# A change to a kernel

A Trainium2 kernel in raw Bass. Each change is traced through the code before it is run; then its result is given, and at the end why.

## The inputs

From the reference program:

~~~python
D_MODEL = 1024
BATCH = 1
SEQ = 128
DEPTH = 2
DEC_BATCH = 1
DEC_SEQ = 256
PAST_LEN = 128
GRID_W = 64
N_EVEN = (DEPTH + 1) // 2
N_ODD = DEPTH // 2
EPS = 1e-6
Q_BLOCK = 128
ROPE_THETA = 10000.0
SSD_HEADS = 16
SSD_HEADDIM = 64
SSD_INNER = SSD_HEADS * SSD_HEADDIM
SSD_GROUPS = 2
SSD_STATE = 64
SSD_CONV = 3
SSD_CHUNK = 128
SSD_CONV_DIM = SSD_INNER + 2 * SSD_GROUPS * SSD_STATE
MLA_HEADS = 8
MLA_Q_LORA = 256
MLA_KV_LORA = 128
MLA_NOPE = 64
MLA_ROPE = 32
MLA_V = 64
MLA_QK = MLA_NOPE + MLA_ROPE
EVEN_SPLITS = (SSD_INNER,
               SSD_INNER + SSD_CONV_DIM,
               SSD_INNER + SSD_CONV_DIM + SSD_HEADS,
               SSD_INNER + SSD_CONV_DIM + SSD_HEADS + MLA_Q_LORA)
E_IN = EVEN_SPLITS[-1] + MLA_KV_LORA + MLA_ROPE
E_OUT = SSD_INNER + MLA_HEADS * MLA_V
GQA_HEADS = 16
GQA_KV_HEADS = 4
GQA_HEAD_DIM = 64
ODD_SPLITS = (GQA_HEADS * GQA_HEAD_DIM, (GQA_HEADS + GQA_KV_HEADS) * GQA_HEAD_DIM)
O_OUT = GQA_HEADS * GQA_HEAD_DIM
TOP_K = 2
~~~

The reference program's inputs, by name, type and shape:

~~~text
x_prompt: float32 [1, 128, 1024]
x_sample: float32 [1, 256, 1024]
c: float32 [1, 1024]
state_ssd_fwd: float32 [1, 1, 16, 64, 64]
state_ssd_bwd: float32 [1, 1, 16, 64, 64]
cache_mla_ckv: float32 [1, 1, 128, 128]
cache_mla_kpe: float32 [1, 1, 128, 32]
cache_gqa_k: float32 [1, 1, 128, 4, 64]
cache_gqa_v: float32 [1, 1, 128, 4, 64]
c_ctx: float32 [1024]
g_mix: float32 [2, 1024]
g_ffn: float32 [2, 1024]
w_ada: float32 [2, 1024, 6144]
b_ada: float32 [2, 6144]
w_router: float32 [1024, 16]
router_bias: float32 [16]
w_exp_gate: float32 [2, 16, 1024, 256]
w_exp_up: float32 [2, 16, 1024, 256]
w_exp_down: float32 [2, 16, 256, 1024]
w_in_even: float32 [1, 1024, 2736]
ssd_conv_w: float32 [1, 3, 1280]
ssd_conv_b: float32 [1, 1280]
ssd_a_log_fwd: float32 [1, 16]
ssd_a_log_bwd: float32 [1, 16]
ssd_dt_bias_fwd: float32 [1, 16]
ssd_dt_bias_bwd: float32 [1, 16]
ssd_d: float32 [1, 16]
ssd_norm: float32 [1, 1024]
mla_q_a_norm: float32 [1, 256]
mla_w_q_b: float32 [1, 256, 768]
mla_kv_a_norm: float32 [1, 128]
mla_w_kv_b: float32 [1, 128, 1024]
mla_q_norm: float32 [1, 96]
mla_k_norm: float32 [1, 96]
w_out_even: float32 [1, 1536, 1024]
w_in_odd: float32 [1, 1024, 1536]
gqa_q_norm: float32 [1, 64]
gqa_k_norm: float32 [1, 64]
w_out_odd: float32 [1, 1024, 1024]
~~~

## The kernel

This version passes the check below. Parts that the changes do not touch are left out, as marked.

~~~python
import math
from contextlib import ExitStack
import numpy as np
import concourse.bass as bass
from concourse import mybir
P = 128
D = 1024
DC = D // P
T = 384
NT = T // P
DEPTH = 2
EPS = 1e-6
HS, PS, NS = 16, 64, 64
HG = HS // 2
HM, NOPE, ROPE, VM = 8, 64, 32, 64
QM = NOPE + ROPE
HQ, HKV, HD = 16, 4, 64
NE, NG, GS, FE = 16, 4, 4, 256
# ... lines 19 to 21 left out
SLOT = 3072
RING = 8
# ... lines 24 to 31 left out
S_MOE1 = S_OUTO + N_OUTO
N_SLOTS = S_MOE1 + N_MOE
BIG = 1e30
SMALL = [("ident", P), ("ones", P), ("tri_f", P), ("tri_b", P), ("mask_f", P), ("mask_b", P),
         ("cos_e", 2 * ROPE), ("sin_e", 2 * ROPE), ("cos_o", 2 * HD), ("sin_o", 2 * HD),
         ("g_mix", DEPTH * DC), ("g_ffn", DEPTH * DC), ("b_ada", DEPTH * 48), ("conv_w", 3 * CONV_C), ("conv_b", CONV_C),
# ... lines 38 to 44 stand in the diff
    OFF[_n] = (_at, _w)
    _at += _w
N_SMALL = _at
def build(nc, small_d, x_d, w_d, y_d, stf_d, stb_d, ckv_d, kpe_d, gk_d, gv_d):
    f32 = mybir.dt.float32
    ALU = mybir.AluOpType
    ACT = mybir.ActivationFunctionType
    AX = mybir.AxisListType
    MUL, ADD, SUB, MAX, MIN, EQ = ALU.mult, ALU.add, ALU.subtract, ALU.max, ALU.min, ALU.is_equal
    ctx = ExitStack()
    with ctx:
        sb = lambda name, n: ctx.enter_context(nc.sbuf_tensor(name, [P, n], f32))
        sem = lambda name: ctx.enter_context(nc.semaphore(name))
        ring = ctx.enter_context(nc.sbuf_tensor("ring", [P, RING, SLOT], f32))
        xT = ctx.enter_context(nc.sbuf_tensor("xT", [P, DC, T], f32))
# ... lines 60 to 66 stand in the diff
        def sm(name):
            o, w = OFF[name]
            return small[:, o:o + w]
        ident, ones = sm("ident"), sm("ones")
        tri = [sm("tri_f"), sm("tri_b")]
        mask = [sm("mask_f"), sm("mask_b")]
        def region(base, *widths):
            out, at = [], base
            for w in widths:
                out.append(U[:, at:at + w])
                at += w
            assert at <= U_SIZE, at
            return out
        mod = [misc[:, 0:96], misc[:, 96:192]]
# ... lines 81 to 100 left out
        h0 = [sm("h0")[:, 0:512], sm("h0")[:, 512:1024]]
# ... lines 102 to 108 left out
        mkt, mot = region(TAIL, HM * QM, HM * VM)
        mss = e_sm[:, 864:872]
        lsq = hTt[:, 0:1152]
        lr = [mkT[:, 0:384], mkT[:, 384:768]]
        qkv, gkT, gPb, gPTb, oT, gkt, gsq, got, odd_sm = region(
            0, NT * 1536, HKV * 512, 768, 768, 3072, 512, 1024, 1024, 200)
        qkv3 = qkv.rearrange("p (t n) -> p t n", t=NT)
        gkT3 = gkT.rearrange("p (h n) -> p h n", h=HKV)
# ... lines 117 to 128 stand in the diff
            xtok_ready xtok_used xdt_ready g_ready seg_ready dec_ready s_ready diag_done xw_ready st_done
# ... lines 130 to 138 stand in the diff
            jobs.append((name, by))
        STEPS = [(2, False), (1, True), (2, True), (0, True)]
        STATES = [(1,), (0,), (), (0, 1)]
        def attention_jobs(kind, heads):
            units = [(t, h) for t in range(NT) for h in range(heads)]
            job((kind, "s", 0), "A")
            for u in range(len(units)):
                if u + 1 < len(units):
                    job((kind, "s", u + 1), "A")
                job((kind, "pT", u), "D")
# ... lines 149 to 151 left out
        for l in range(DEPTH):
# ... lines 153 to 194 left out
            else:
                for s in range(N_INO):
                    for t in range(NT):
                        job(("in", s, t), "A" if s % 2 else "D")
                for t in range(NT):
                    job(("gqT", t, 0), "A")
                    job(("gqT", t, 1), "A")
                    job(("gkT", t), "A")
                job(("gkT", 3), "A")
                attention_jobs("gqa", HQ)
            for c in range(DC):
# ... lines 206 to 213 stand in the diff
        emptied, _cnt = [], {"A": 0, "D": 0}
        for n, by in jobs:
            _cnt[by] += 1
            emptied.append((by, _cnt[by]))
        free_of = {"A": S["free_act"], "D": S["free_dve"]}
        bank = lambda j: ps[:, j % RB, :]
# ... lines 220 to 222 left out
        TILE = [slice(P * t, P * t + P) for t in range(NT)]
        SEG = [slice(0, P), slice(P, T)]
        block = ctx.enter_context(nc.Block())
        @block.sync
        def _(sp):
            def load(n, at, wait):
                if wait is not None:
                    sp.wait_ge(S["slot_used"], wait)
                sp.dma_start(ring[:, at, :], w_d[bass.ds(n, 1), :, :].rearrange("a p n -> p (a n)")).then_inc(slot_full[at], 16)
# ... lines 232 to 238 left out
            sp.wait_ge(S["x_new"], 4 * DC)
            sp.dma_start(y_d, xT[:, :, :]).then_inc(outs["y"], 16)
            for n in outs:
                sp.wait_ge(outs[n], 16)
        @block.tensor
        def _(pe):
            at = [0]
            def fill(*name):
                j = at[0]
                assert jobs[j][0] == name, (jobs[j], name)
                if j >= RB:
                    by, n = emptied[j - RB]
                    pe.wait_ge(free_of[by], n)
                at[0] += 1
                return bank(j)
            def filled(ins):
                ins.then_inc(S["job_done"], 1)
            def slot(n):
                pe.wait_ge(slot_full[n % RING], 16 * (n // RING + 1))
                return ring[:, n % RING, :]
            def used(ins):
                ins.then_inc(S["slot_used"], 1)
            mm = pe.matmul
            def ada(l, j):
# ... lines 263 to 273 left out
                if j == N_ADA - 1:
                    pe.drain().then_inc(S["ada_done"], 1)
# ... lines 276 to 327 left out
            def project_out(l, n_k, cols, first, src):
                pe.wait_ge(S["o_ready"], NT * (l + 1))
                for j, n in enumerate(cols):
                    w = slot(first + j)[:, 0:n_k * P * n].rearrange("p (k n) -> p k n", k=n_k)
                    for m in range(n):
                        b = fill("out", l, sum(cols[:j]) + m)
                        ins = project("out", b[:, 0:T], lambda k: w[:, k, P * m:P * m + P], src, n_k)
                        filled(ins)
                    pe.drain().then_inc(S["slot_used"], 1)
            def moe(l):
                sum_squares(l, 1)
                pe.wait_ge(S["h_ready"], 2 * l + 2)
                b = fill("rt", l)
                wr = sm("w_router").rearrange("p (k e) -> p k e", k=DC)
# ... lines 342 to 393 stand in the diff
            sum_squares(0, 0)
            pe.wait_ge(S["h_ready"], 1)
            wdk = sm("w_dk").rearrange("p (k n) -> p k n", k=DC)
            b = fill("dk")
            for t in range(NT):
                ins = project("dk", b[:, 48 * t:48 * t + 48], lambda k: hT[:, k, TILE[t]], lambda k: wdk[:, k, :])
            filled(ins)
            for s in range(N_INE):
                w = slot(S_INE + s).rearrange("p (k n) -> p k n", k=DC)
# ... lines 403 to 412 left out
                pe.drain().then_inc(S["slot_used"], 1)
# ... lines 414 to 423 left out
            for i, (t, full) in enumerate(STEPS):
# ... lines 425 to 432 left out
                if full:
# ... lines 434 to 444 left out
                    def diag(u):
                        q, d = u // 2, u % 2
                        pe.wait_ge(S["s_ready"], base + u + 1)
                        for h in range(4):
                            hh = 4 * (q % 2) + h
# ... lines 450 to 523 left out
            for s in range(N_INO):
# ... lines 525 to 528 left out
                pe.drain().then_inc(S["slot_used"], 1)
# ... lines 530 to 554 left out
        def _(act):
            n_chain, n_taken = [0], [0]
            mine = [j for j, (_, by) in enumerate(jobs) if by == "A"]
            def link(ins):
                n_chain[0] += 1
                ins.then_inc(S["chain_act"], 1)
                act.wait_ge(S["chain_act"], n_chain[0])
            def take(*name):
                j = mine[n_taken[0]]
                assert jobs[j][0] == name, (jobs[j], name)
                act.wait_ge(S["job_done"], j + 1)
                n_taken[0] += 1
                return bank(j)
            def emptied_by(ins):
                ins.then_inc(S["free_act"], 1)
# ... lines 570 to 576 left out
            act.dma_start(xT[:, :, :], x_d).then_inc(S["in_x"], 16)
            act.wait_ge(S["in_small"], 16)
            A(condS, sm("cond"), ACT.Silu).then_inc(S["cond_ready"], 1)
            def norm(l, i):
                if l == 0 and i == 0:
                    act.wait_ge(S["in_x"], 16)
                else:
                    act.wait_ge(S["x_new"], DC * (2 * l + i))
                A(hT, xT[:, :, :], ACT.Square).then_inc(S["sq_ready"], 1)
# ... lines 586 to 589 left out
                act.sem_inc(S["free_act"], 1)
            def attention(kind, heads, Pb, nm, rs, oT_of):
                base = 0 if kind == "mla" else NT * HM
                units = [(t, h) for t in range(NT) for h in range(heads)]
                for u, (t, h) in enumerate(units):
# ... lines 595 to 602 left out
                    act.sem_inc(S["free_act"], 1)
# ... lines 604 to 606 left out
            def turned(kind, heads, t, oT_of):
                for k in range(heads // 8):
                    b = take(kind, "oT", t, k)
                    ins = act.copy(oT_of(t, k), b[:, 0:512].rearrange("p (c t) -> p c t", c=4))
                    emptied_by(ins)
                act.wait_ge(S["free_act"], emptied[index[(kind, "oT", t, heads // 8 - 1)]][1])
                act.sem_inc(S["o_ready"], 1)
            def qk_rsqrt(n_step, ss, n, scale):
                act.wait_ge(S["qk_sq"], n_step + 1)
                rsqrt(ss, ss, n, scale).then_inc(S["qk_r"], 1)
            def moe(l):
                norm(l, 1)
                b = take("rt", l)
# ... lines 620 to 637 stand in the diff
                act.wait_ge(S["xc_raw"], c + 1)
                A(xc3[:, c, :], xc3[:, c, :], ACT.Silu, bias=convb[:, c:c + 1]).then_inc(S["xc_ready"], 1)
            act.wait_ge(S["h_ready"], 1)
            for c in range(CONV_C):
                b = take("xbc", c)
# ... lines 643 to 646 left out
                act.copy(xr[c % 2][:, 1:129], b[:, 0:P])
                act.copy(xr[c % 2][:, 130:386], b[:, P:T]).then_inc(S["xr_ready"], 1)
                act.wait_ge(S["xr_ready"], c + 1)
                act.sem_inc(S["free_act"], 1)
# ... lines 651 to 653 left out
            for i, (lo, w) in enumerate([(0, 256), (256, 384), (640, 384)]):
                for t in range(NT):
                    b = take("z", i, t)
                    A(zs3[:, t, lo:lo + w], b[:, 0:w], ACT.Silu).then_inc(S["z_ready"], 1)
                    act.wait_ge(S["z_ready"], 3 * i + t + 1)
                    act.sem_inc(S["free_act"], 1)
# ... lines 660 to 669 left out
            for i, (t, full) in enumerate(STEPS):
# ... lines 671 to 678 left out
                act.sem_inc(S["xtok_ready"], 1)
                if full:
# ... lines 681 to 684 left out
                    act.sem_inc(S["g_ready"], 1)
# ... lines 686 to 690 left out
                    rsqrt(ssd_r, ssd_r, D).then_inc(S["ynorm_ready"], 1)
# ... lines 692 to 697 left out
            for k, n in ((0, 2 * P), (1, P)):
                b = take("sl", k)
                link(A(lr[k], b[:, 0:T], ACT.Ln, bias=EPS, scale=1.0 / n))
                act.sem_inc(S["free_act"], 1)
                A(lr[k], lr[k], ACT.Exp, scale=-0.5).then_inc(S["lr_ready"], 1)
            mkt3 = mkt.rearrange("p (h n) -> p h n", h=HM)
            def turn_qk(name, i, out):
                for hh in range(2):
                    b = take(name, i, hh)
                    act.copy(out(hh), b[0:QM, :].rearrange("p (h n) -> p h n", h=4)).then_inc(S["qkT_ready"], 1)
                    act.wait_ge(S["qkT_ready"], 2 * (i + (NT if name == "kT" else 0)) + hh + 1)
                    act.sem_inc(S["free_act"], 1)
            for t in range(NT):
# ... lines 711 to 714 left out
                act.sem_inc(S["qt_copied"], 1)
                qk_rsqrt(t, mss, QM, QM ** -0.5)
                turn_qk("qT", t, lambda hh: mqT3[0:QM, 4 * hh:4 * hh + 4, TILE[t]])
            for s in range(4):
# ... lines 719 to 724 left out
                act.sem_inc(S["qt_copied"], 1)
# ... lines 726 to 730 left out
            for s in range(1, N_INO, 2):
                for t in range(NT):
# ... lines 733 to 735 left out
                    act.copy(qkv3[:, t, 384 * s:384 * s + 384], b[:, 0:384]).then_inc(S["qkv_ready"], 1)
                    act.wait_ge(S["qkv_ready"], NT * (s // 2) + t + 1)
                    act.sem_inc(S["free_act"], 1)
            n_t = [2 * (NT + 4)]
            def turn_gqa(out, *name):
                b = take(*name)
                n_t[0] += 1
                act.copy(out, b[:, :].rearrange("p (h n) -> p h n", h=4)).then_inc(S["qkT_ready"], 1)
                act.wait_ge(S["qkT_ready"], n_t[0])
                act.sem_inc(S["free_act"], 1)
# ... lines 746 to 755 left out
        def _(dve):
            n_chain, n_taken = [0], [0]
            mine = [j for j, (_, by) in enumerate(jobs) if by == "D"]
            def link(ins):
                n_chain[0] += 1
                ins.then_inc(S["chain_dve"], 1)
                dve.wait_ge(S["chain_dve"], n_chain[0])
            def take(*name):
                j = mine[n_taken[0]]
                assert jobs[j][0] == name, (jobs[j], name)
                dve.wait_ge(S["job_done"], j + 1)
                n_taken[0] += 1
                return bank(j)
            def emptied_by(ins):
                ins.then_inc(S["free_dve"], 1)
            def after(*name):
                dve.wait_ge(S["job_done"], index[name] + 1)
            tt, ts, stt = dve.tensor_tensor, dve.tensor_scalar, dve.scalar_tensor_tensor
            def spread(ap, n):
                return ap.unsqueeze(2).broadcast_to([ap.shape[0], ap.shape[1], n])
            def over(ap, n):
# ... lines 777 to 779 left out
            def modulation(l):
                dve.wait_ge(S["ada_done"], l + 1)
                b_ada = sm("b_ada")[:, 48 * l:48 * l + 48]
                tt(mod[l].rearrange("p (c n) -> p c n", n=2), ps[:, 7, 0:96].rearrange("p (c n) -> p c n", n=2),
                   spread(b_ada, 2), ADD).then_inc(S["mod_ready"], 1)
# ... lines 785 to 799 left out
            def residual(l, part, name):
                gt = mod[l][:, 16 * part:16 * part + 16]
                for c in range(DC):
                    b = take(name, l, c)
                    for s in range(2):
                        ins = stt(xT[:, c, SEG[s]], b[:, SEG[s]], gt[:, 2 * c + s:2 * c + s + 1], xT[:, c, SEG[s]], MUL, ADD)
                    ins.then_inc(S["x_new"], 1)
                    dve.wait_ge(S["x_new"], DC * (2 * l + (part == 5)) + c + 1)
                    dve.sem_inc(S["free_dve"], 1)
# ... lines 809 to 819 left out
            def qk_norm(n_step, x, nh, n, gain, ss, tmp, cos, sin, rope_at):
                link(tt(tmp, x, x, MUL))
                dve.tensor_reduce(ss, tmp, AX.X, ADD).then_inc(S["qk_sq"], 1)
# ... lines 823 to 827 left out
            def attention(kind, heads, nm, rs, Pb, PTb, ot):
# ... lines 829 to 835 left out
                for u, (t, h) in enumerate(units):
# ... lines 837 to 844 left out
                    dve.sem_inc(S["free_dve"], 1)
# ... lines 846 to 854 left out
            def gates_of(l):
                fw = sm("first_wins")
                s, sel, msel, key, oh1, ms2, oh2 = rt48[1], rt48[2], rt48[3], rt48[4], rt48[5], rt48[6], rt48[7]
# ... lines 858 to 878 left out
                pick(rt12[9], rt12[8], NG, fw[:, 0:NG], rt3[0:2])
                link(tt(msel.rearrange("p (q n) -> p q n", n=GS), v, spread(rt12[9], GS), MUL))
                link(ts(rt12[10], rt12[9], -1.0, BIG, ADD, MUL))
                link(tt(msel.rearrange("p (q n) -> p q n", n=GS), msel.rearrange("p (q n) -> p q n", n=GS), spread(rt12[10], GS), ADD))
                pick(oh1, msel, NE, fw[:, NG:], rt3[2:4])
                link(stt(ms2, oh1, -3 * BIG, msel, MUL, ADD))
                pick(oh2, ms2, NE, fw[:, NG:], rt3[4:6])
                link(tt(oh1, oh1, oh2, ADD))
                link(tt(oh1, oh1, s, MUL))
                link(dve.tensor_reduce(rt3[6], cut3(oh1), AX.X, ADD))
# ... lines 889 to 924 stand in the diff
            dve.wait_ge(S["h_ready"], 1)
            for i in range(2):
                for c in (0, 129, 386):
                    link(dve.memset(xr[i][:, c:c + 1], 0.0))
            dve.sem_inc(S["xr_used"], 1)
            b = take("dk")
            emptied_by(dve.tensor_copy(dk, b[:, 0:144]))
            dve.wait_ge(S["free_dve"], 1)
            dve.sem_inc(S["dk_copied"], 1)
            cw = sm("conv_w")
            for c in range(CONV_C):
# ... lines 936 to 939 left out
                stt(o, r[:, 2:387], cw[:, 2 * CONV_C + c:2 * CONV_C + c + 1], o, MUL, ADD).then_inc(S["xc_raw"], 1)
# ... lines 941 to 953 left out
            dve.sem_inc(S["dt_ready"], 1)
            b = take("cum")
            emptied_by(ts(e96[4], b[:, 0:96], -1.0, None, MUL))
            dve.wait_ge(S["free_dve"], emptied[index[("cum",)]][1])
# ... lines 958 to 960 left out
            dve.wait_ge(S["free_dve"], emptied[index[("tot",)]][1])
            dve.sem_inc(S["cum_copied"], 1)
# ... lines 963 to 965 left out
            for i, (t, full) in enumerate(STEPS):
                dve.wait_ge(S["xtok_ready"], i + 1)
                col = lambda d: slice(48 * d + HS * t, 48 * d + HS * t + HS)
                if full:
# ... lines 970 to 972 left out
                    def segment(u):
# ... lines 974 to 982 left out
                        dve.sem_inc(S["free_dve"], 1)
                    def scores(u):
# ... lines 985 to 988 left out
                        tt(cut(dec[d], 4), cut(dec[d], 4), over(Gs2[q // 2], 4), MUL).then_inc(S["s_ready"], 1)
# ... lines 990 to 997 left out
                    if t:
                        for d in range(2):
                            for g in range(2):
                                b = take("off", i, d, g)
                                link(tt(cut(ytmp, 8), cut(b[:, 0:512], 8), spread(e96[5][:, 48 * d + HS * t + 8 * g:48 * d + HS * t + 8 * g + 8], PS), MUL))
                                dve.sem_inc(S["free_dve"], 1)
                                link(tt(ytok[:, 512 * g:512 * g + 512], ytok[:, 512 * g:512 * g + 512], ytmp, ADD))
                    dve.wait_ge(S["z_ready"], 3 * NT)
                    tt(ytok, ytok, zs3[:, t, :], MUL).then_inc(S["ysq_ready"], 1)
                    dve.wait_ge(S["ynorm_ready"], nfull + 1)
                    ts(ytok, ytok, ssd_r[:, 0:1], None, MUL).then_inc(S["ynormed"], 1)
                    after("yT", i, 1)
                    nfull += 1
                for d in STATES[i]:
                    link(tt(cut(xw, HS), cut(xtok, HS), spread(e96[7][:, col(d)], PS), MUL))
                    dve.sem_inc(S["xw_ready"], 1)
# ... lines 1014 to 1024 left out
                    dve.sem_inc(S["free_dve"], 1)
                    dve.sem_inc(S["st_done"], 1)
                dve.sem_inc(S["xtok_used"], 1)
            tt(lsq, lat, lat, MUL).then_inc(S["lsq_ready"], 1)
# ... lines 1029 to 1035 left out
            for k in range(NT + 4):
                s = k - NT
                dve.wait_ge(S["qt_copied"], k + 1)
                if s >= 0:
                    kpe = dk3[:, s, HS:48] if s < NT else sm("kpe_cache")
# ... lines 1041 to 1045 left out
                dve.sem_inc(S["qk_ready"], 1)
# ... lines 1047 to 1051 left out
            for n in ("ckv", "kpe", "stf", "stb"):
                dve.wait_ge(outs[n], 16)
            dve.sem_inc(S["xr_used"], 1)
# ... lines 1055 to 1058 left out
            dve.wait_ge(S["free_dve"], emptied[index[("in", 2, NT - 1)]][1])
            dve.wait_ge(S["qkv_ready"], 2 * NT)
            step = NT + 4
            for t in range(NT):
                for x, nh, g in ((qkv3[:, t, 0:1024], HQ, "gq_norm"), (qkv3[:, t, 1024:1280], HKV, "gk_norm")):
# ... lines 1064 to 1070 left out
                    dve.sem_inc(S["qk_ready"], 1)
# ... lines 1072 to 1074 left out
                link(dve.tensor_copy(cut(gkt, HKV)[:, :, 64 * i:64 * i + 64], cut(sm("k_cache"), HKV)))
            dve.sem_inc(S["qk_ready"], 1)
# ... lines 1077 to 1080 left out
        def _(pool):
            pool.wait_ge(S["dk_copied"], 1)
            pool.dma_start(kpe_d, dk3[:, 0, HS:48]).then_inc(outs["kpe"], 16)
            pool.wait_ge(S["st_done"], 4)
            pool.dma_start(stf_d, h0[0]).then_inc(outs["stf"], 16)
            pool.dma_start(stb_d, h0[1]).then_inc(outs["stb"], 16)
            pool.wait_ge(S["latn_ready"], 1)
            pool.dma_start(ckv_d, latT[:, 2, 0:P]).then_inc(outs["ckv"], 16)
            pool.wait_ge(S["qk_ready"], NT + 4 + 2)
            pool.dma_start(gk_d, qkv3[:, 0, 1024:1280]).then_inc(outs["gk"], 16)
            pool.dma_start(gv_d, qkv3[:, 0, 1280:1536]).then_inc(outs["gv"], 16)
def _constants():
    f = np.float32
    j, i = np.arange(P)[:, None], np.arange(P)[None, :]
# ... lines 1095 to 1100 stand in the diff
        half = n // 4
        inv = np.power(f(THETA), -np.arange(half, dtype=f) / f(half)).astype(f)
        cos, sin = [], []
        for pos in (tok // GRID_W, tok % GRID_W):
            ang = pos.astype(f)[:, None] * inv[None, :]
            cos += [np.cos(ang)] * 2
            sin += [-np.sin(ang), np.sin(ang)]
        for kind, parts in (("cos_", cos), ("sin_", sin)):
            a = np.concatenate(parts, axis=1).astype(f)
# ... lines 1110 to 1114 left out
def _rows(v):
    return np.tile(np.asarray(v).reshape(1, -1), (P, 1))
# ... lines 1117 to 1120 left out
def kernel(**inputs):
# ... lines 1122 to 1128 left out
    c.update(g_mix=_chunks(a["g_mix"]), g_ffn=_chunks(a["g_ffn"]), b_ada=_chunks(a["b_ada"]),
# ... lines 1130 to 1137 left out
             k_cache=a["cache_gqa_k"][0, 0].reshape(P, -1), v_cache=a["cache_gqa_v"][0, 0].reshape(P, -1),
             h0=np.concatenate([state(a["state_ssd_fwd"]), state(a["state_ssd_bwd"])], axis=1),
# ... lines 1140 to 1142 left out
    slots = np.zeros((N_SLOTS, P, SLOT), w_in.dtype)
# ... lines 1144 to 1159 left out
    ins = [nc.dram_tensor(n, v.shape, mybir.dt.from_np(v.dtype), kind="ExternalInput").ap() for n, v in arrays.items()]
# ... lines 1161 to 1170 left out
~~~

## The check

Each version is built for the chip and then run in the instruction-level simulator with its race detector on. The run must end, and the outputs must be finite and agree with the reference within bounds. A version can fail by a data race, a semaphore race, a deadlock, NaN or inf, wrong values, a read of memory that it has not written, or a refusal by the build. The simulator fills memory that was never written with NaN and refuses most reads of bytes that still belong to an earlier tile.

## Change 1, to the kernel above

~~~diff
--- before.py
+++ after.py
@@ -38,7 +38,7 @@
          ("ssd_norm", DC), ("q_a_norm", 2), ("kv_a_norm", 1), ("cond", 2 * DC),
          ("q_norm", QM), ("k_norm", QM), ("gq_norm", HD), ("gk_norm", HD), ("router_bias", NE),
          ("a_log", 2 * HS), ("dt_bias", 2 * HS), ("d_skip", HS), ("first_wins", NG + NE),
-         ("ckv_cache", P), ("kpe_cache", ROPE), ("k_cache", HKV * HD), ("v_cache", HKV * HD), ("h0", 2 * HG * PS),
+         ("slots", P), ("ckv_cache", P), ("kpe_cache", ROPE), ("k_cache", HKV * HD), ("v_cache", HKV * HD), ("h0", 2 * HG * PS),
          ("w_router", DC * NE), ("w_dk", DC * 48), ("w_q_b", 2 * HM * QM), ("w_kv_b", HM * (NOPE + VM))]
 OFF, _at = {}, 0
 for _n, _w in SMALL:
@@ -60,7 +60,7 @@
         hTt = sb("hT", DC * T)
         small = sb("small", N_SMALL)
         misc = sb("misc", 256)
-        U_SIZE = 15240
+        U_SIZE = 15110
         U = sb("U", U_SIZE)
         ps = ctx.enter_context(nc.psum_tensor("ps", [P, 8, 512], f32))
         hT = hTt[:, :].rearrange("p (c t) -> p c t", c=DC)
@@ -117,12 +117,22 @@
         gqT3 = hTt[:, :].rearrange("p (h n) -> p h n", h=8)
         oT3 = oT.rearrange("p (c t) -> p c t", c=8)
         gnm, grs, gss = odd_sm[:, 0:48], odd_sm[:, 48:96], odd_sm[:, 96:112]
-        yacc, sil, act_b, actT, gcur, rt = region(0, NT * D, 512, 512, 512, NT * GS, 1600)
-        yacc3 = yacc.rearrange("p (t n) -> p t n", t=NT)
+        htok, xg, xgT, S_sb, sel, yacc, sil, act_b, actT, rt = region(
+            0, NT * D, D, NT * D, NT * T, NT * P, NT * D, 512, 512, 512, 1100)
+        htok3 = htok.rearrange("p (t n) -> p t n", t=NT)
+        xgT3 = xgT.rearrange("p (b n) -> p b n", b=NT)
+        yacc3 = yacc.rearrange("p (b n) -> p b n", b=NT)
         rt48 = [rt[:, 48 * i:48 * i + 48] for i in range(12)]
         rt12 = [rt[:, 576 + 12 * i:576 + 12 * i + 12] for i in range(12)]
         rt3 = [rt[:, 720 + 3 * i:720 + 3 * i + 3] for i in range(8)]
         gates = rt48[11]
+        posm = rt[:, 760:772]
+        gslot = rt[:, 776:776 + NT * GS]
+        gcur = rt[:, 824:824 + NT * GS]
+        sil_of, act_of, actT_of = ([x[:, 0:256], x[:, 256:512], xg[:, 256 * i:256 * i + 256]] for i, x in enumerate((sil, act_b, actT)))
+        pcol = rt[:, 804:807]
+        flags_f = rt[:, 808:816]
+        flags = rt[:, 816:824].bitcast(mybir.dt.int32)
         names = """in_small in_x cond_ready ada_done mod_ready sq_ready ss_used r_ready h_ready ab_ready slot_used job_done
             free_act free_dve chain_dve chain_act xr_ready xr_used xc_raw xc_ready z_ready lat_copied
             dk_copied e_in e_mid dt_ready cum_copied e_cum
@@ -130,9 +140,13 @@
             ytok_ready ysq_ready ynorm_ready ynormed yT_ready ssd_done lsq_ready lr_ready latn_ready
             qt_copied qk_sq qk_r qk_ready kt_nope qkT_ready
             max_ready p_ready pt_ready pv_done o_tok o_ready x_new
-            qkv_ready rt_exp gates_ready sil_ready act_ready tr_done trc_ready dn_done acc_ready au_done gcur_ready""".split()
+            qkv_ready rt_exp gates_ready flags_ready
+            sel_ready xg_done xg_copied gslot_ready xgT_done xgT_by_act xgT_by_dve ysum_ready sc_done sc_used gcur_ready""".split()
         S = {n: sem(n) for n in names}
         slot_full = [sem(f"slot_full{i}") for i in range(RING)]
+        steps = "au_done sil_ready act_ready tr_done trc_ready dn_done acc_ready".split()
+        MAIN = {n: sem(n) for n in steps}
+        OVER = {n: sem("over_" + n) for n in steps}
         outs = {n: sem("stored_" + n) for n in ("y", "stf", "stb", "ckv", "kpe", "gk", "gv")}
         jobs = []
         def job(name, by):
@@ -206,8 +220,9 @@
                 job(("out", l, c), "D")
             job(("ss", l, 1), "A")
             job(("rt", l), "A")
-            for c in range(DC):
-                job(("moe", l, c), "D")
+            for j in range(2 * NT):
+                job(("htok", l, j), "A")
+            job(("pos", l), "D")
         RB = 5
         index = {n: i for i, (n, _) in enumerate(jobs)}
         assert len(index) == len(jobs)
@@ -342,52 +357,110 @@
                 for t in range(NT):
                     ins = project("rt", b[:, NE * t:NE * t + NE], lambda k: hT[:, k, TILE[t]], lambda k: wr[:, k, :])
                 filled(ins)
+                for j in range(2 * NT):
+                    b = fill("htok", l, j)
+                    for c in range(4):
+                        ins = pe.transpose(b[:, P * c:P * c + P], hT[:, 4 * (j % 2) + c, TILE[j // 2]], ident)
+                    filled(ins)
+                pe.wait_ge(S["gates_ready"], l + 1)
+                b = fill("pos", l)
+                for t in range(NT):
+                    for v in range(t + 1):
+                        mm(b[:, NG * t:NG * t + NG], ones if v < t else tri[0], rt12[9][:, NG * v:NG * v + NG], start=(v == 0), stop=(v == t))
+                for v in range(NT):
+                    ins = mm(b[:, 12:16], ones, rt12[9][:, NG * v:NG * v + NG], start=(v == 0), stop=(v == NT - 1))
+                filled(ins)
                 for by in "AD":
                     pe.wait_ge(free_of[by], max([n for o, n in emptied[:at[0]] if o == by]))
                 pe.wait_ge(S["mod_ready"], 2)
-                pe.wait_ge(S["gates_ready"], l + 1)
+                pe.wait_ge(S["flags_ready"], l + 1)
                 first = S_MOE1 if l else S_MOE0
-                n_u = 4 * NT
-                tot = NG * n_u * l
                 with pe.Fori(0, NG) as g:
-                    def down(v):
-                        e, t = v // NT, v % NT
-                        a2 = (first + 2 * e + 1) % RING
-                        pe.wait_ge(S["act_ready"], g * n_u + (tot + v + 1))
-                        for j in range(2):
-                            ins = pe.transpose(ps[:, 2 + v % 2, P * j:P * j + P], act_b[:, 256 * (v % 2) + P * j:256 * (v % 2) + P * j + P], ident)
-                        ins.then_inc(S["tr_done"], 1)
-                        pe.wait_ge(S["trc_ready"], g * n_u + (tot + v + 1))
-                        if v >= 2:
-                            pe.wait_ge(S["acc_ready"], g * n_u + (tot + v - 1))
-                        for hh in range(2):
-                            for j in range(2):
-                                ins = mm(ps[:, 4 + 2 * (v % 2) + hh, :], actT[:, 256 * (v % 2) + P * j:256 * (v % 2) + P * j + P],
-                                         ring[:, a2, 1024 + 1024 * j + 512 * hh:1024 + 1024 * j + 512 * hh + 512], start=(j == 0), stop=(j == 1))
-                        ins.then_inc(S["dn_done"], 1)
-                        if t == NT - 1:
-                            pe.drain().then_inc(S["slot_used"], 2)
-                    for u in range(n_u):
-                        e, t = u // NT, u % NT
+                    def count(per_group, n):
+                        return g * per_group + (per_group * NG * l + n)
+                    def gather(b):
+                        pe.wait_ge(S["sel_ready"], count(NT, b + 1))
+                        for t in range(NT):
+                            p = sel[:, P * t:P * t + P]
+                            for h in range(2):
+                                mm(ps[:, 4 + h, :], p, htok3[:, t, 512 * h:512 * h + 512], start=(t == 0), stop=(t == NT - 1))
+                            mm(ps[:, 6, 0:GS], p, gcur[:, GS * t:GS * t + GS], start=(t == 0), stop=(t == NT - 1))
+                        for t in range(NT):
+                            ins = pe.transpose(ps[:, 3, P * t:P * t + P], sel[:, P * t:P * t + P], ident)
+                        ins.then_inc(S["xg_done"], 1)
+                        pe.wait_ge(S["xg_copied"], count(NT, b + 1))
+                        pe.wait_ge(S["gslot_ready"], count(NT, b + 1))
+                        for c in range(DC):
+                            ins = pe.transpose(ps[:, 2 + c // 4, P * (c % 4):P * (c % 4) + P], xg[:, P * c:P * c + P], ident)
+                        ins.then_inc(S["xgT_done"], 1)
+                        pe.wait_ge(S["xgT_by_act"], count(NT, b + 1))
+                        pe.wait_ge(S["xgT_by_dve"], count(NT, b + 1))
+                    def up(e, b, M, bank_, per, n):
                         a1, a2 = (first + 2 * e) % RING, (first + 2 * e + 1) % RING
-                        if t == 0:
-                            pe.wait_ge(slot_full[a1], g * 16 + 16 * ((first + 2 * e) // RING + 1))
-                            pe.wait_ge(slot_full[a2], g * 16 + 16 * ((first + 2 * e + 1) // RING + 1))
-                        if u >= 2:
-                            pe.wait_ge(S["act_ready"], g * n_u + (tot + u - 1))
                         for k in range(DC):
                             w = ring[:, a1, 512 * k:512 * k + 512] if k < 6 else ring[:, a2, 512 * (k - 6):512 * (k - 6) + 512]
-                            ins = mm(ps[:, u % 2, :], hT[:, k, TILE[t]], w, start=(k == 0), stop=(k == DC - 1))
-                        ins.then_inc(S["au_done"], 1)
-                        if u:
-                            down(u - 1)
-                    down(n_u - 1)
-                    pe.wait_ge(S["acc_ready"], g * n_u + (tot + n_u))
-                for c in range(DC):
-                    b = fill("moe", l, c)
-                    for t in range(NT):
-                        ins = pe.transpose(b[:, P * t:P * t + P], yacc3[:, t, P * c:P * c + P], ident)
-                    filled(ins)
+                            ins = mm(ps[:, bank_, :], xgT3[:, b, P * k:P * k + P], w, start=(k == 0), stop=(k == DC - 1))
+                        ins.then_inc(M["au_done"], 1)
+                    def down(e, M, at_, bank_t, bank_y, per, n):
+                        a2 = (first + 2 * e + 1) % RING
+                        pe.wait_ge(M["act_ready"], count(per, n + 1))
+                        for j in range(2):
+                            ins = pe.transpose(ps[:, bank_t, P * j:P * j + P], act_of[at_][:, P * j:P * j + P], ident)
+                        ins.then_inc(M["tr_done"], 1)
+                        pe.wait_ge(M["trc_ready"], count(per, n + 1))
+                        if n:
+                            pe.wait_ge(M["acc_ready"], count(per, n))
+                        for h in range(2):
+                            for j in range(2):
+                                ins = mm(ps[:, bank_y + h, :], actT_of[at_][:, P * j:P * j + P],
+                                         ring[:, a2, 1024 + 1024 * j + 512 * h:1024 + 1024 * j + 512 * h + 512], start=(j == 0), stop=(j == 1))
+                        ins.then_inc(M["dn_done"], 1)
+                    def scatter(b):
+                        pe.wait_ge(S["ysum_ready"], count(NT, b + 1))
+                        for c in range(DC):
+                            if c >= 4:
+                                pe.wait_ge(S["sc_used"], count(NT * DC, DC * b + c - 3))
+                            mm(ps[:, 4 + c % 4, 0:T], yacc3[:, b, P * c:P * c + P], S_sb[:, T * b:T * b + T],
+                               start=True, stop=True).then_inc(S["sc_done"], 1)
+                        pe.wait_ge(S["sc_used"], count(NT * DC, DC * b + DC))
+                    over = [pe.value_load(flags[0:1, bass.ds(g * 2 + b, 1)], min_val=0, max_val=1) for b in range(2)]
+                    gather(0)
+                    for b in (1, 2):
+                        with pe.If(over[b - 1]):
+                            gather(b)
+                        with pe.Else():
+                            for k in ("xg_done", "xgT_done"):
+                                pe.wait_ge(S[k], count(NT, b))
+                                pe.sem_inc(S[k], 1)
+                    for e in range(GS):
+                        for a in (first + 2 * e, first + 2 * e + 1):
+                            pe.wait_ge(slot_full[a % RING], g * 16 + 16 * (a // RING + 1))
+                        if e >= 2:
+                            pe.wait_ge(MAIN["act_ready"], count(GS, e - 1))
+                        up(e, 0, MAIN, e % 2, GS, e)
+                        if e:
+                            down(e - 1, MAIN, (e - 1) % 2, 2, 4, GS, e - 1)
+                            pe.drain().then_inc(S["slot_used"], 2)
+                        for b in (1, 2):
+                            n = 2 * e + b - 1
+                            with pe.If(over[b - 1]):
+                                up(e, b, OVER, 3, 2 * GS, n)
+                                down(e, OVER, 2, 3, 6, 2 * GS, n)
+                                pe.wait_ge(OVER["acc_ready"], count(2 * GS, n + 1))
+                            with pe.Else():
+                                for k in ("au_done", "tr_done", "dn_done"):
+                                    if n:
+                                        pe.wait_ge(OVER[k], count(2 * GS, n))
+                                    pe.sem_inc(OVER[k], 1)
+                    down(GS - 1, MAIN, (GS - 1) % 2, 2, 4, GS, GS - 1)
+                    pe.drain().then_inc(S["slot_used"], 2)
+                    scatter(0)
+                    for b in (1, 2):
+                        with pe.If(over[b - 1]):
+                            scatter(b)
+                        with pe.Else():
+                            pe.wait_ge(S["sc_done"], count(NT * DC, DC * b))
+                            pe.sem_inc(S["sc_done"], DC)
             pe.wait_ge(S["in_small"], 16)
             for j in range(N_ADA):
                 ada(0, j)
@@ -620,18 +693,51 @@
                 A(rt48[0], b[:, 0:48], ACT.Exp, scale=-1.0).then_inc(S["rt_exp"], 1)
                 act.wait_ge(S["rt_exp"], l + 1)
                 act.sem_inc(S["free_act"], 1)
-                n_u = 4 * NT
-                tot = NG * n_u * l
+                for n in ("gk", "gv") if l else ():
+                    act.wait_ge(outs[n], 16)
+                for j in range(2 * NT):
+                    b = take("htok", l, j)
+                    emptied_by(act.copy(htok3[:, j // 2, 512 * (j % 2):512 * (j % 2) + 512], b[:, :]))
+                act.wait_ge(S["flags_ready"], l + 1)
                 with act.Fori(0, NG) as g:
-                    def turned_act(v):
-                        act.wait_ge(S["tr_done"], g * n_u + (tot + v + 1))
-                        act.copy(actT[:, 256 * (v % 2):256 * (v % 2) + 256], ps[:, 2 + v % 2, 0:256]).then_inc(S["trc_ready"], 1)
-                    for u in range(n_u):
-                        act.wait_ge(S["au_done"], g * n_u + (tot + u + 1))
-                        A(sil[:, 256 * (u % 2):256 * (u % 2) + 256], ps[:, u % 2, 0:256], ACT.Silu).then_inc(S["sil_ready"], 1)
-                        if u:
-                            turned_act(u - 1)
-                    turned_act(n_u - 1)
+                    def count(per_group, n):
+                        return g * per_group + (per_group * NG * l + n)
+                    def gather(b):
+                        act.wait_ge(S["xg_done"], count(NT, b + 1))
+                        act.copy(S_sb[:, T * b:T * b + T], ps[:, 3, 0:T])
+                        act.copy(xg, ps[:, 4:6, :].rearrange("p a n -> p (a n)")).then_inc(S["xg_copied"], 1)
+                        act.wait_ge(S["xgT_done"], count(NT, b + 1))
+                        act.copy(xgT3[:, b, 512:1024], ps[:, 3, :]).then_inc(S["xgT_by_act"], 1)
+                    def silu(M, at_, bank_, per, n):
+                        act.wait_ge(M["au_done"], count(per, n + 1))
+                        A(sil_of[at_], ps[:, bank_, 0:256], ACT.Silu).then_inc(M["sil_ready"], 1)
+                    def turned_act(M, at_, bank_t, per, n):
+                        act.wait_ge(M["tr_done"], count(per, n + 1))
+                        act.copy(actT_of[at_], ps[:, bank_t, 0:256]).then_inc(M["trc_ready"], 1)
+                    over = [act.value_load(flags[0:1, bass.ds(g * 2 + b, 1)], min_val=0, max_val=1) for b in range(2)]
+                    gather(0)
+                    for b in (1, 2):
+                        with act.If(over[b - 1]):
+                            gather(b)
+                        with act.Else():
+                            for k in ("xg_copied", "xgT_by_act"):
+                                act.wait_ge(S[k], count(NT, b))
+                                act.sem_inc(S[k], 1)
+                    for e in range(GS):
+                        silu(MAIN, e % 2, e % 2, GS, e)
+                        if e:
+                            turned_act(MAIN, (e - 1) % 2, 2, GS, e - 1)
+                        for b in (1, 2):
+                            n = 2 * e + b - 1
+                            with act.If(over[b - 1]):
+                                silu(OVER, 2, 3, 2 * GS, n)
+                                turned_act(OVER, 2, 3, 2 * GS, n)
+                            with act.Else():
+                                for k in ("sil_ready", "trc_ready"):
+                                    if n:
+                                        act.wait_ge(OVER[k], count(2 * GS, n))
+                                    act.sem_inc(OVER[k], 1)
+                    turned_act(MAIN, (GS - 1) % 2, 2, GS, GS - 1)
             norm(0, 0)
             convb = sm("conv_b")
             def conv_silu(c):
@@ -889,36 +995,90 @@
                 link(dve.reciprocal(rt3[7], rt3[6]))
                 link(tt(cut3(gates), cut3(oh1), spread(rt3[7], NE), MUL))
                 dve.sem_inc(S["gates_ready"], 1)
+                b = take("pos", l)
+                link(tt(posm, b[:, 0:12], rt12[9], MUL))
+                for n in range(2):
+                    link(ts(flags_f.rearrange("p (g n) -> p g n", n=2)[:, :, n], b[:, 12:16], float(P * (n + 1)), None, ALU.is_gt))
+                link(dve.tensor_copy(flags, flags_f))
+                dve.sem_inc(S["free_dve"], 1)
+                dve.sem_inc(S["flags_ready"], 1)
             def moe(l):
                 norm(l, 1)
-                if l:
-                    for n in ("gk", "gv"):
-                        dve.wait_ge(outs[n], 16)
+                for n in ("gk", "gv") if l else ("ckv", "kpe"):
+                    dve.wait_ge(outs[n], 16)
                 dve.wait_ge(S["rt_exp"], l + 1)
                 gates_of(l)
-                link(dve.memset(yacc, 0.0))
-                n_u = 4 * NT
-                tot = NG * n_u * l
                 gates3 = gates.rearrange("p (t e) -> p t e", t=NT)
+                posm3 = posm.rearrange("p (t g) -> p t g", t=NT)
+                gt = mod[l][:, 16 * 5:16 * 6]
                 with dve.Fori(0, NG) as g:
-                    def add(v):
-                        t = v % NT
-                        dve.wait_ge(S["dn_done"], g * n_u + (tot + v + 1))
-                        tt(yacc3[:, t, :].rearrange("p (k n) -> p k n", k=2), yacc3[:, t, :].rearrange("p (k n) -> p k n", k=2),
-                           ps[:, 4 + 2 * (v % 2):6 + 2 * (v % 2), :], ADD).then_inc(S["acc_ready"], 1)
-                    dve.tensor_copy(gcur.rearrange("p (t e) -> p t e", t=NT), gates3[:, :, bass.ds(g * GS, GS)]).then_inc(S["gcur_ready"], 1)
+                    def count(per_group, n):
+                        return g * per_group + (per_group * NG * l + n)
+                    def gather(b):
+                        for t in range(NT):
+                            ins = ts(sel[:, P * t:P * t + P], sm("slots"), float(P * b), pcol[:, t:t + 1], ADD, EQ)
+                        ins.then_inc(S["sel_ready"], 1)
+                        dve.wait_ge(S["xg_done"], count(NT, b + 1))
+                        dve.tensor_copy(gslot[:, GS * b:GS * b + GS], ps[:, 6, 0:GS]).then_inc(S["gslot_ready"], 1)
+                        dve.wait_ge(S["xgT_done"], count(NT, b + 1))
+                        dve.tensor_copy(xgT3[:, b, 0:512], ps[:, 2, :]).then_inc(S["xgT_by_dve"], 1)
+                    def product(e, b, M, at_, bank_, per, n):
+                        dve.wait_ge(M["sil_ready"], count(per, n + 1))
+                        stt(act_of[at_], ps[:, bank_, 256:512], gslot[:, GS * b + e:GS * b + e + 1],
+                            sil_of[at_], MUL, MUL).then_inc(M["act_ready"], 1)
+                    def add(e, b, M, bank_y, per, n):
+                        dve.wait_ge(M["dn_done"], count(per, n + 1))
+                        y = yacc3[:, b, :].rearrange("p (k n) -> p k n", k=2)
+                        if e:
+                            ins = tt(y, y, ps[:, bank_y:bank_y + 2, :], ADD)
+                        else:
+                            ins = dve.tensor_copy(y, ps[:, bank_y:bank_y + 2, :])
+                        ins.then_inc(M["acc_ready"], 1)
+                    def scatter(b):
+                        dve.wait_ge((MAIN if b == 0 else OVER)["acc_ready"], count(GS, GS) if b == 0 else count(2 * GS, 2 * (GS - 1) + b))
+                        dve.sem_inc(S["ysum_ready"], 1)
+                        for c in range(DC):
+                            dve.wait_ge(S["sc_done"], count(NT * DC, DC * b + c + 1))
+                            for q in range(2):
+                                ins = stt(xT[:, c, SEG[q]], ps[:, 4 + c % 4, SEG[q]], gt[:, 2 * c + q:2 * c + q + 1], xT[:, c, SEG[q]], MUL, ADD)
+                            ins.then_inc(S["sc_used"], 1)
+                    over = [dve.value_load(flags[0:1, bass.ds(g * 2 + b, 1)], min_val=0, max_val=1) for b in range(2)]
+                    dve.tensor_copy(gcur.rearrange("p (t e) -> p t e", t=NT), gates3[:, :, bass.ds(g * GS, GS)])
+                    dve.tensor_copy(pcol.unsqueeze(2), posm3[:, :, bass.ds(g, 1)]).then_inc(S["gcur_ready"], 1)
                     dve.wait_ge(S["gcur_ready"], g + (NG * l + 1))
-                    for u in range(n_u):
-                        e, t = u // NT, u % NT
-                        if u >= 3:
-                            dve.wait_ge(S["acc_ready"], g * n_u + (tot + u - 1))
-                        dve.wait_ge(S["sil_ready"], g * n_u + (tot + u + 1))
-                        stt(act_b[:, 256 * (u % 2):256 * (u % 2) + 256], ps[:, u % 2, 256:512], gcur[:, GS * t + e:GS * t + e + 1],
-                            sil[:, 256 * (u % 2):256 * (u % 2) + 256], MUL, MUL).then_inc(S["act_ready"], 1)
-                        if u:
-                            add(u - 1)
-                    add(n_u - 1)
-                residual(l, 5, "moe")
+                    gather(0)
+                    for b in (1, 2):
+                        with dve.If(over[b - 1]):
+                            gather(b)
+                        with dve.Else():
+                            for k in ("sel_ready", "gslot_ready", "xgT_by_dve"):
+                                dve.wait_ge(S[k], count(NT, b))
+                                dve.sem_inc(S[k], 1)
+                    for e in range(GS):
+                        product(e, 0, MAIN, e % 2, e % 2, GS, e)
+                        if e:
+                            add(e - 1, 0, MAIN, 4, GS, e - 1)
+                        for b in (1, 2):
+                            n = 2 * e + b - 1
+                            with dve.If(over[b - 1]):
+                                product(e, b, OVER, 2, 3, 2 * GS, n)
+                                add(e, b, OVER, 6, 2 * GS, n)
+                            with dve.Else():
+                                for k in ("act_ready", "acc_ready"):
+                                    if n:
+                                        dve.wait_ge(OVER[k], count(2 * GS, n))
+                                    dve.sem_inc(OVER[k], 1)
+                    add(GS - 1, 0, MAIN, 4, GS, GS - 1)
+                    scatter(0)
+                    for b in (1, 2):
+                        with dve.If(over[b - 1]):
+                            scatter(b)
+                        with dve.Else():
+                            dve.sem_inc(S["ysum_ready"], 1)
+                            dve.wait_ge(S["sc_used"], count(NT * DC, DC * b))
+                            dve.sem_inc(S["sc_used"], DC)
+                dve.wait_ge(S["sc_used"], NT * DC * NG * (l + 1))
+                dve.sem_inc(S["x_new"], DC)
             dve.wait_ge(S["in_small"], 16)
             modulation(0)
             norm(0, 0)
@@ -1095,6 +1255,7 @@
     c = {"ident": (i == j).astype(f), "ones": np.ones((P, P), f),
          "tri_f": (j <= i).astype(f), "tri_b": (j >= i).astype(f),
          "mask_f": np.where(j <= i, f(0), f(-BIG)), "mask_b": np.where(j >= i, f(0), f(-BIG)),
+         "slots": np.tile(np.arange(1, P + 1).astype(f), (P, 1)),
          "first_wins": np.tile(np.concatenate([np.arange(NG, 0, -1), np.arange(NE, 0, -1)]).astype(f), (P, 1))}
     tok = np.arange(2 * P)
     for name, n in (("e", ROPE), ("o", HD)):
~~~

### Trace

1. Hunks in order.
 - `SMALL` gains `slots` (128 columns) and `U_SIZE` falls from 15240 to 15110.
 - The MoE region of `U` is redrawn as htok, xg, xgT, S_sb, sel, yacc, sil, act_b, actT, rt.
 - New semaphores appear, with `MAIN` and `OVER` sets.
 - Jobs `moe` become six `htok` (A) and one `pos` (D).
 - PE `moe` becomes gather, up, down, scatter on banks 0 to 7, with `If`/`Else` on `flags`. ACT and DVE mirror it.
 - `gates_of` adds `posm` and `flags`. `slots` holds 1..128 in each row.

2. Space. `SMALL` sums to 6679 words with `slots`, or 26716 bytes. The ring is 98304, xT and hT 12288 each, U 60440 and misc 1024. The total is 211060 bytes against about 212992 usable, 8 bytes less than before. The MoE region ends at 3072+1024+3072+1152+384+3072+1536+1100 = 14412. The odd region ends at 14024. The even layouts and `TAIL` are left out, so their assert against 15110 cannot be formed.

3. Small names in `rt`. rt48 ends at 576, rt12 at 720 and rt3 at 744. Then come posm 760:772, gslot 776:788, pcol 804:807, flags_f 808:816, flags 816:824 and gcur 824:836. None overlap. The generator gives three lists. Entry 2 of each is `xg[0:256]`, `[256:512]`, `[512:768]`.

4. Does `pos` count correctly? `tri_f` is 1 for j<=i, so as stationary operand it gives an inclusive count, and `ones` adds earlier tiles. `rt12[9]` marks the picked group. Each 4-column group finishes before the next start flag. That flag clears the bank's written bits but keeps data, as the Trainium skill says of PSUM, so finished columns stay. Columns 12:16 hold totals on all rows. Flags at g*2+n test total >128 and >256. `posm` is 0 outside the group, and slots+128b starts at 1, so no false match exists.

5. Does the data path keep indices? htok is [token, feature]. The gather with `sel` [token, slot] gives xg [slot, feature] in banks 4,5 and gates in bank 6. Transposes to banks 2,3 give xgT. Scatter multiplies yacc [slot, feature] by S_sb [slot, token], giving [feature, token], the layout of xT. The residual scalar `2*c+q` is that of `residual`. Empty slots give zeros, not unwritten values.

6. Prologue order. PE fills rt, htok 0..5, pos; the A and D lists match. ACT's htok copies increment `free_act`, and PE waits for the maximum of both free semaphores before the loop, so htok is complete and banks 0 to 4 are empty. Bank 7 is covered by `mod_ready` 2. `flags_ready` follows a `link`, so all three value loads see finished flags.

7. Gather by hand, g=0, l=0. DVE copies gcur and pcol, waits gcur_ready 1, writes sel; sel_ready=1. PE gathers; xg_done=1. ACT copies bank 3 to S_sb, then banks 4,5; xg_copied=1. DVE copies bank 6; gslot_ready=1. PE waits for both before transposing into 2,3. The S_sb copy carries no increment, but the skill calls ACT a strict FIFO, and the later copy carries it. Then xgT_by_act and xgT_by_dve are both waited for. sel is rewritten only after the DVE's waits on xg_done and xgT_done.

8. If b=1 is skipped, PE waits xg_done >= 1 and adds 1, and DVE and ACT do likewise on their own semaphores. Each semaphore has one incrementing engine, and all engines read the same flag, so counts reach 3 per group either way. For g=3, l=1, `count(3, 3)` is 9+12+3 = 24, equal to 8 groups of 3.

9. MAIN steps. At e=2 PE waits act_ready 1, meaning product 0 has freed bank 0 and sil 0. down(0) runs at e=1: act_ready 1, transpose to bank 2, trc_ready 1, matmuls to 4,5. down(1) waits acc_ready 1 first. DVE runs product(1) before add(0), and ACT silu(1) before turned_act(0), the order PE needs, so no cycle appears. Is act_b half 0 rewritten early at e=2? add(0) has already waited dn_done 1, and PE's transposes precede that. The yacc read-after-write in add(1) is ordered through acc_ready 1, PE and dn_done 2.

10. OVER steps share bank 3 for up and transpose. The transpose waits act_ready n+1, which follows the silu and the product, so both readers have left. PE waits acc_ready before moving on, so banks 6,7 and the xg pieces are free. At n=0, bank 6 was freed by gslot_ready. In the skip branch each engine advances its own counters; at n=7 the wait is for 7.

11. Slots. The OVER use of expert e ends before iteration e+1, where down(e), a drain and +2 follow. Hence the ring gets 8 releases per group, as before.

12. Scatter. ysum_ready follows acc_ready 4 (MAIN), or 2*3+b for OVER: 7 and 8, matching n=6 and 7. PE waits sc_used before reusing a bank at c>=4 and for all 8 at the end, so block b+1's read of xT[:, c] is ordered after block b's write through sc_used and sc_done. A skipped block adds 8 on both sides, for 24 per group; the final wait is 96(l+1). `x_new` then rises by 8 in one step, matching `norm` and the store.

13. Do the new areas collide with pending stores? In layer 1, htok covers qkv tile 0, and ACT waits for gk and gv. In layer 0, ACT writes U[0:3072] with no wait on ckv or kpe. The earlier version memset yacc over that range with no such wait either and passed the race detector, which suggests that those sources lie elsewhere. The loop writes follow flags_ready, which follows DVE's waits on ckv and kpe. One write is outside both: ACT's Exp into rt48[0], now at 13312:13360. The layouts of dk and latT are left out, so this cannot be closed from the printed lines.

14. Removed lines. The yacc memset is replaced by `tensor_copy` at e==0. The moe jobs and their bank waits are replaced by sc_used. hT's last reader is now the htok transposes, ahead of the next norm.

15. Operand rules. No DVE instruction takes two PSUM tensors, and no matmul exceeds one bank. The mixed immediate and pointer in `sel` share fp32.

16. Weighing. No certain fault was found. The riskiest new access is the repeated accumulation into xT, closed by `pe.wait_ge(S["sc_used"], count(NT * DC, DC * b + DC))`. What remains open is hidden even-layer layout, a race in step 13 or an assert in step 2. The forecast is a pass.

Verdict before the run: it passes the check (chance of passing: 74 in 100).

### Result

The version passed the check.

## Why change 1 passed

A near version failed with a data race:

~~~text
RaceCondition: Single-core race (core 0)
WRITE(U) without proper synchronization with prior op READ(U) that updates stored_gk to 16, but this WRITE only waited on stored_gk >= 0. The prior op is SDMA packets on SWDGE queue 0 (qPoolDynamic) engines 0,1,2,3,4,5,6,7,8,9,10,11,12,13,14,15 (#4 on engine 0).
Prior Instruction I-8309 :  PL DMACopy wait:S[qk_ready]>=9 out=[dt.float32@gk_out_set:[[256, 128], [1, 256]]] in=[dt.float32@U_set+1024:[[15110, 128], [1, 256]]] queue=qPoolDynamic mode=Copy oob_is_err=True cce_op=AluOpType.bypass single_packet=False ant_dge_precooked=False  update:S[stored_gk]+=16
[cut]
~~~

From that version to this one:

~~~diff
--- before.py
+++ after.py
@@ -694,4 +694,6 @@
                 act.wait_ge(S["rt_exp"], l + 1)
                 act.sem_inc(S["free_act"], 1)
+                for n in ("gk", "gv") if l else ():
+                    act.wait_ge(outs[n], 16)
                 for j in range(2 * NT):
                     b = take("htok", l, j)
~~~

The easiest place to break was layer 1's new ACT write. The Pool queue stores `gk_d` from `qkv3[:, 0, 1024:1280]` and `gv_d` from `qkv3[:, 0, 1280:1536]`, both in `U`. The new `htok` also starts at 0 of `U`, and ACT's copy for j=2 fills columns 1024 to 1535, over both sources.

Before the change, DVE first wrote that range, with `link(dve.memset(yacc, 0.0))` after its own waits on `gk` and `gv`. Those waits do not order ACT. PE issues the `htok` transposes before `pe.wait_ge(S["gates_ready"], l + 1)`, so ACT can take them while DVE is still waiting.

What keeps it right is `act.wait_ge(outs[n], 16)` ahead of ACT's copies. The two versions differ only in that loop. Without it the message names a write of `U` that waited on `stored_gk >= 0` against I-8309, which reads 256 columns at `U_set+1024`. The writing instruction is cut; it is likely the j=2 copy.

The deciding rule is the message's: an engine's write over a store's source must be ordered after that store's completion, as by a wait for its full increment. The DMA page agrees that only the full 16 means that all data has landed.

On a chip. No chip run of this version is shown, and a pass in the simulator leaves that open.

The trace in hindsight. The forecast was right. Step 13 decided it: it saw that `htok` covers qkv tile 0 and that ACT itself waits for `gk` and `gv`. 

Step 16 named the accumulation into `xT` as the riskiest access, while the near version failed at the access of step 13. The result settles for the simulator the doubts left open there and in step 2: the even layout meets its assert, and neither the layer 0 copies nor the Exp into `rt48[0]` raised a race. Step 13's inference about the `ckv` and `kpe` sources rested on the earlier version's pass, as the layouts were left out. Step 7 leaned on ACT's FIFO for the uncounted `S_sb` copy.

To carry over. When a change gives an engine a new, earlier write into a reused buffer, check that this engine itself is ordered after any DMA still reading those bytes; a wait on another engine helps only if a semaphore carries it over.
